# A change to a kernel

A Trainium2 kernel in Tile. Each change is traced through the code before it is run; then its result is given, and at the end why.

## The inputs

From the reference program:

~~~python
D_MODEL = 1024
BATCH = 1
SEQ = 128
DEPTH = 1
DEC_BATCH = 1
DEC_SEQ = 512
PAST_LEN = 128
GRID_W = 64
N_HEADS = 8
N_KV_HEADS = 2
HEAD_DIM = 128
KV_REP = N_HEADS // N_KV_HEADS
ATTN_W = N_HEADS * HEAD_DIM
KV_W = N_KV_HEADS * HEAD_DIM
ROPE_THETA = 10000.0
Q_BLOCK = 128
CONV_W = D_MODEL
CONV_K = 3
D_INNER = 2 * D_MODEL
SSD_HEADDIM = 64
N_SSD_HEADS = D_INNER // SSD_HEADDIM
N_SSD_GROUPS = 8
SSD_HPG = N_SSD_HEADS // N_SSD_GROUPS
D_STATE = 128
SSD_CONV_DIM = D_INNER + 2 * N_SSD_GROUPS * D_STATE
CHUNK = 128
D_FF = -(-8 * D_MODEL // 768) * 256
N_BRANCH = 3
IN_SIZES = (ATTN_W, KV_W, KV_W, CONV_W, CONV_W, CONV_W, D_INNER, SSD_CONV_DIM, 2 * N_SSD_HEADS, N_BRANCH * D_MODEL)
IN_DIM = sum(IN_SIZES)
EPS = 1e-6
kernel_name = 'hybrid_gated_attn_conv_ssd_diffusion_step'
_drawn_inputs = setup_inputs
def setup_inputs(seed: int = 0) -> dict:
    key = jax.random.key(seed)
    ks = iter(jax.random.split(key, 40))
    f32 = jnp.float32
    def nrm(shape, scale):
        return jax.random.normal(next(ks), shape, f32) * scale
    dt0 = jnp.exp(jax.random.uniform(next(ks), (DEPTH, 2, N_SSD_HEADS), f32, np.log(1e-3), np.log(1e-1)))
    return {
        'x_prompt': nrm((BATCH, SEQ, D_MODEL), 1.0),
        'x_sample': nrm((DEC_BATCH, DEC_SEQ, D_MODEL), 1.0),
        'c': nrm((DEC_BATCH, D_MODEL), 1.0),
        'cache_k': nrm((DEC_BATCH, DEPTH, PAST_LEN, N_KV_HEADS, HEAD_DIM), 1.0),
        'cache_v': nrm((DEC_BATCH, DEPTH, PAST_LEN, N_KV_HEADS, HEAD_DIM), 1.0),
        'state_ssd': nrm((DEC_BATCH, DEPTH, 2, N_SSD_HEADS, SSD_HEADDIM, D_STATE), 0.1),
        'c_ctx': nrm((D_MODEL,), 1.0),
        'ada_w': nrm((DEPTH, D_MODEL, 6 * D_MODEL), 0.5 * D_MODEL ** -0.5),
        'ada_b': nrm((DEPTH, 6 * D_MODEL), 0.02),
        'norm1_g': 1.0 + nrm((DEPTH, D_MODEL), 0.02),
        'norm2_g': 1.0 + nrm((DEPTH, D_MODEL), 0.02),
        'w_in': nrm((DEPTH, D_MODEL, IN_DIM), D_MODEL ** -0.5),
        'q_norm_g': 1.0 + nrm((DEPTH, HEAD_DIM), 0.02),
        'k_norm_g': 1.0 + nrm((DEPTH, HEAD_DIM), 0.02),
        'w_attn_o': nrm((DEPTH, ATTN_W, D_MODEL), ATTN_W ** -0.5),
        'conv_w': nrm((DEPTH, CONV_K, CONV_W), CONV_K ** -0.5),
        'w_conv_o': nrm((DEPTH, CONV_W, D_MODEL), CONV_W ** -0.5),
        'ssd_conv_w': nrm((DEPTH, CONV_K, SSD_CONV_DIM), CONV_K ** -0.5),
        'ssd_conv_b': nrm((DEPTH, SSD_CONV_DIM), 0.02),
        'ssd_dt_bias': dt0 + jnp.log(-jnp.expm1(-dt0)),
        'ssd_a_log': jnp.log(jax.random.uniform(next(ks), (DEPTH, 2, N_SSD_HEADS), f32, 1.0, 16.0)),
        'ssd_d': 1.0 + nrm((DEPTH, N_SSD_HEADS), 0.1),
        'ssd_norm_g': 1.0 + nrm((DEPTH, D_INNER), 0.02),
        'w_ssd_o': nrm((DEPTH, D_INNER, D_MODEL), D_INNER ** -0.5),
        'w_merge': nrm((DEPTH, D_MODEL, D_MODEL), D_MODEL ** -0.5),
        'ffn_w1': nrm((DEPTH, D_MODEL, 2 * D_FF), D_MODEL ** -0.5),
        'ffn_w2': nrm((DEPTH, D_FF, D_MODEL), D_FF ** -0.5),
    }
def setup_inputs(seed=0):
    import zlib
    import numpy as np
    out = dict(_drawn_inputs(seed))
    spreads = {}
    factors = {'cache_k': 8.0,
     'cache_v': 8.0,
     'state_ssd': 3.678,
     'norm2_g': 8.0,
     'q_norm_g': 8.0,
     'k_norm_g': 8.123,
     'ssd_d': 8.0,
     'ssd_norm_g': 21.422}
    for name, (base, spread) in spreads.items():
        noise = np.random.default_rng([zlib.crc32(name.encode()), seed]).standard_normal(out[name].shape)
        drawn = base * np.exp(spread * noise) if base else spread * noise
        out[name] = __import__('jax').numpy.asarray(drawn.astype(out[name].dtype))
    for name, factor in factors.items():
        out[name] = (out[name] * factor).astype(out[name].dtype)
    return out
~~~

## The kernel

This version passes the check below. Parts that the changes do not touch are left out, as marked.

~~~python
from contextlib import ExitStack, contextmanager
import numpy as np
import concourse.bass as bass
import concourse.tile as tile
from concourse import mybir
from concourse._compat import with_exitstack
F32 = mybir.dt.float32
F32R = mybir.dt.float32r
AF = mybir.ActivationFunctionType
ALU = mybir.AluOpType
AX = mybir.AxisListType
P = 128
D = 1024
KB = D // P
NLAT = 512
NCTX = 128
T = NLAT + NCTX
NT = T // P
HT = T // 2
NHEAD = 8
NKV = 2
HD = 128
NG = 8
HPG = 4
HP = 64
NS = 128
GW = HPG * HP
DFF = 2816
EPS = 1e-6
SCALE = HD ** -0.5
SEGS = ((0, NLAT), (NLAT, NCTX))
PIECES = ((0, 0, HT, 0), (1, HT, NLAT - HT, 0), (1, NLAT, NCTX, 1))
FF_PARTS = ((0, 1), (2, 3), (4, 5), (6, 7), (8, 9), (10,))
ADA_SPLIT = (1, 2)
C_ID, C_U, C_L, C_ONE, C_MF, C_MB = (i * P for i in range(6))
C_COS = 6 * P
C_SIN = C_COS + 4 * P
C_END = C_SIN + 4 * P
def f32(t):
    return t.bitcast(F32)
class Op:
    def __init__(self, hi, lo):
        self.hi, self.lo = hi, lo
    def __getitem__(self, i):
        return Op(self.hi[i], self.lo[i])
class Weights:
    def __init__(self, tiles):
        self.tiles = tiles
    def __getitem__(self, i):
        return self.tiles[i[1] // 4][i[0], i[1] % 4, i[2]]
class Quarters(Weights):
    def __getitem__(self, i):
        return self.tiles[i[1] // 4][i[0], i[2].start // P, i[1] % 4]
class PsumPool:
    def __init__(self, pool, n_acc):
        self.pool, self.n_acc = pool, n_acc
        self.tile = pool.tile
@with_exitstack
def layer_kernel(
    ctx: ExitStack,
    tc: tile.TileContext,
    consts, xF, cF, crows, cols, ada1, ada2, rows, w_dt, w_k, w_v, w_q, w_cv, w_x, w_bc, w_z,
    w_gt, w_ao, w_co, w_so, w_mg, w_f1, w_f2, cacheKT, cacheV, state,
    outF, new_k, new_v, new_s,
):
    nc = tc.nc
    pe, act, dve, pool = nc.tensor, nc.scalar, nc.vector, nc.gpsimd
    mult, add, sub = ALU.mult, ALU.add, ALU.subtract
    uid = [0]
    def nm(s):
        uid[0] += 1
        return f"{s}_{uid[0]}"
    const = ctx.enter_context(tc.tile_pool(name="const", bufs=1))
    hpool = ctx.enter_context(tc.tile_pool(name="hpool", bufs=2 * KB))
    wp = ctx.enter_context(tc.tile_pool(name="wp", bufs=2))
    fs = ctx.enter_context(tc.tile_pool(name="fs", bufs=8))
    dr = ctx.enter_context(tc.tile_pool(name="dr", bufs=1, space=bass.MemoryType.DRAM))
    def slot(p=None, tag="s", dt=F32, bufs=None):
        kw = {} if bufs is None else {"bufs": bufs}
        return (p or fs).tile([P, T], dt, tag=tag, name=nm(tag), **kw)
    cst = const.tile([P, C_COS], F32, name="cst")
    ident = cst[:, C_ID:C_ID + P]
    tri_f = cst[:, C_U:C_U + P]
    tri_b = cst[:, C_L:C_L + P]
    ones = cst[:, C_ONE:C_ONE + P]
    masks = cst[:, C_MF:C_MB + P].rearrange("p (d i) -> p d i", d=2)
    par = const.tile([P, cols.shape[1]], F32, name="par")
# ... lines 88 to 92 left out
    rws = const.tile([P, rows.shape[0]], F32, name="rws")
    gq, gk = rws[:, 0:128], rws[:, 128:256]
    dtb, alog, dskip = rws[:, 256:320], rws[:, 320:384], rws[:, 384:416]
    half = const.tile([P, 16], F32, name="half")
    dve.memset(half, -0.5)
    mod1 = const.tile([P, KB, 2, 2], F32, name="mod1")
    mod2 = const.tile([P, 32, 2], F32, name="mod2")
    A1 = const.tile([P, KB, 2], F32, name="A1")
    A2 = const.tile([P, KB, 2], F32, name="A2")
    ssq = const.tile([P, NT, NG], F32, name="ssq")
    D_o = dr.tile([NHEAD, P, T], F32, name="D_o")
    D_c = dr.tile([KB, P, T], F32, name="D_c")
    D_y = dr.tile([16, P, T], F32, name="D_y")
    D_a = dr.tile([64, T], F32, name="D_a")
    D_g = dr.tile([3 * KB, P, T], F32, name="D_g")
    psums = []
    def acc():
        return psums[-1].tile([P, 2, 512], F32, tag="acc", name=nm("acc"), bufs=psums[-1].n_acc)
    def mx():
        return psums[-1].tile([P, 512], F32, tag="mx", name=nm("mx"), bufs=8 - 2 * psums[-1].n_acc)
    @contextmanager
    def psum(n_acc):
        with tc.tile_pool(name=nm("psum"), bufs=2, space=bass.MemoryType.PSUM) as p:
            psums.append(PsumPool(p, n_acc))
            yield
            psums.pop()
    def split(hi_t, lo_t, src, scale=None):
        if scale is None:
            act.copy(hi_t, src)
            dve.tensor_tensor(lo_t, src, f32(hi_t), op=sub)
        else:
            act.mul(hi_t, src, scale)
            dve.scalar_tensor_tensor(lo_t, src, scale, f32(hi_t), op0=mult, op1=sub)
        return Op(hi_t, lo_t)
    def wtiles(shape):
        out = []
        for tag in ("wh", "wl"):
            t = wp.tile([P, 1024], F32R, tag=tag, name=nm(tag), bufs=4)
            n = int(np.prod(shape))
            names = " ".join("abc"[:len(shape)])
            out.append(t[:, :n].rearrange(f"p ({names}) -> p {names}", **dict(zip("abc", shape))))
        return Op(*out)
    def wraw(src, a, b, n=256):
        t = wp.tile([P, 4, 256], F32, tag="wr", name=nm("wr"), bufs=3)
        nc.sync.dma_start(t[:, :b - a, :n], src[:, a:b])
        return t[:, :b - a, :n]
    def wload(src, k=KB, n=256, urgent=True):
        out = []
        for a in range(0, k, 4):
            b = min(a + 4, k)
            raw, w = wraw(src, a, b, n), wtiles((b - a, n))
            with ExitStack() as pr:
                if urgent:
                    pr.enter_context(tc.high_priority())
                split(w.hi, w.lo, raw)
            out.append(w)
        return Weights(out)
    def qraw(src, a):
        t = wp.tile([P, 2, 4, P], F32, tag="wr", name=nm("wr"), bufs=3)
        nc.sync.dma_start(t, src[:, a])
        return t
    def qload(src):
        out = []
        for a in range(2):
            raw, w = qraw(src, a), wtiles((2, 4, P))
            with tc.high_priority():
                split(w.hi, w.lo, raw)
            out.append(w)
        return Quarters(out)
    def sload(src, sp):
        r0, r1 = qraw(src, 0), qraw(src, 1)
        s31, s24 = (sp.tile([P, 2, 4, P], F32, tag="ws", name=nm("ws"), bufs=2) for _ in range(2))
        w = [wtiles((2, 4, P)) for _ in range(4)]
        with tc.high_priority():
# ... lines 167 to 169 left out
            pool.tensor_tensor(s24[:, 1], s24[:, 0], r1[:, 0], op=add)
            split(w[0].hi[:, 0], w[0].lo[:, 0], r0[:, 0])
            split(w[0].hi[:, 1], w[0].lo[:, 1], s24[:, 0])
            split(w[1].hi, w[1].lo, s31)
            split(w[2].hi, w[2].lo, r1)
            split(w[3].hi[:, 0], w[3].lo[:, 0], s24[:, 1])
        return w
    def sunit(src, forms, uv, sp):
        w = sload(src, sp)
        a, b, c, d = (mx()[:, :HT] for _ in range(4))
        u, v = uv[:, 0], uv[:, 1]
        def product(out, q, form, more=False):
            for i in range(KB // 2):
                l, x = w[q // 2][:, q % 2, i], forms[form][i]
                for j, (y, z) in enumerate(((l.hi, x.hi), (l.hi, x.lo), (l.lo, x.hi))):
                    pe.matmul(out, y, z, start=not more and i == 0 and j == 0, stop=i == KB // 2 - 1 and j == 2,
                              skip_group_check=True)
        def quarters(g):
            product(a, 0, "B11")
            urgently(act.copy, u, a)
            product(b, 1, "T2")
            urgently(dve.tensor_tensor, u, u, b, op=sub)
# ... lines 192 to 194 left out
            urgently(dve.tensor_tensor, g[:, 3], v, d, op=sub)
            product(a, 4, "B21", True)
            product(c, 5, "T4", True)
            urgently(dve.tensor_tensor, g[:, 2], c, u, op=sub)
            product(d, 6, "B22", True)
            urgently(dve.tensor_tensor, g[:, 1], u, d, op=add)
            return a
        return quarters
    def half_op(p, tag, bufs=None):
        t = slot(p, tag, F32R, bufs)
        return Op(t[:, :HT], t[:, HT:])
    def sum_forms(forms, quarter, new, blocks=range(KB // 2), scratch=()):
        scratch = list(scratch)
        for n in ("T1", "T2", "T3", "T4"):
            forms.setdefault(n, [None] * 4)
        for i in blocks:
            b11, b12, b21, b22 = (quarter(n, i) for n in ("B11", "B12", "B21", "B22"))
            t12, t34 = v2(scratch.pop(0) if scratch else slot()), v2(slot())
            dve.tensor_tensor(t12[:, 0], b11, b12, op=sub)
            dve.tensor_tensor(t12[:, 1], t12[:, 0], b22, op=add)
            dve.tensor_tensor(t34[:, 0], b12, b22, op=sub)
            dve.tensor_tensor(t34[:, 1], b21, t12[:, 1], op=sub)
            for n, t in (("T1", t12[:, 0]), ("T2", t12[:, 1]), ("T3", t34[:, 0]), ("T4", t34[:, 1])):
                forms[n][i] = new()
                split(forms[n][i].hi, forms[n][i].lo, t)
    def mm3(out, l, r, start, stop):
        pe.matmul(out, l.hi, r.hi, start=start, stop=False)
        pe.matmul(out, l.hi, r.lo, start=False, stop=False)
        pe.matmul(out, l.lo, r.hi, start=False, stop=stop)
    def bank(ps, e):
        return ps[e][:, :HT] if isinstance(ps, tuple) else ps[:, e, :HT]
    def fblock(ps, w, m, b, k, halves=(0, 1), first=True, last=True, start=0):
        for i in range(start, k):
            l = w[:, i, m * P:(m + 1) * P]
            for j, (x, y) in enumerate(((l.hi, b[i].hi), (l.hi, b[i].lo), (l.lo, b[i].hi))):
                for e in halves:
                    pe.matmul(bank(ps, e), x, y[:, e * HT:(e + 1) * HT], start=first and i == 0 and j == 0,
                              stop=last and i == k - 1 and j == 2)
    def fparts(ps, w, m, n=4):
        s = KB // n
        for a in range(0, KB, s):
            fblock(ps, w, m, h, a + s, first=a == 0, last=a + s == KB, start=a)
            if a + s < KB:
                yield
    def flat(ps):
        return ps.rearrange("p a b -> p (a b)")[:, :T]
    def hv(ps):
        return ps[:, :, :HT]
    def v2(t):
        return t.rearrange("p (a b) -> p a b", a=2)
    def tblock(out, b, blk, w, n=256):
        for i in range(KB):
            mm3(out, b[i][:, blk * P:(blk + 1) * P], w[:, i, :n], i == 0, i == KB - 1)
    def rms_scale(dst, src, n, tmp_pool):
        t = tmp_pool.tile(list(src.shape), F32, tag="rms", name=nm("rms"))
        dve.tensor_scalar(t, src, 1.0 / n, EPS, op0=mult, op1=add)
        pool.tensor_tensor(dst, t, half[:src.shape[0], :src.shape[1]], op=ALU.pow)
    def rowcast(rs, parts, tmp):
        pr = acc()
        lo, hi = parts[0][0], parts[-1][0] + parts[-1][1]
        for a, n, c in parts:
            pe.matmul(flat(pr)[:, a - lo:a - lo + n], rs[:n, c:c + 1].to_broadcast([n, P]), ident[:n, :n], start=True, stop=True)
        rr = slot(tmp)
        dve.tensor_copy(rr[:, lo:hi], flat(pr)[:, :hi - lo])
        return rr
    def rstd(sq, parts, tp):
        st = acc()
        rs = tp.tile([P, len(parts)], F32, tag="rs", name=nm("rs"))
        sv = st[:, 0, :len(parts)]
        if any(n < P for _, n, _ in parts):
            dve.memset(sv, 0.0)
        for a, n, c in parts:
            pe.matmul(sv[:n, c:c + 1], sq[:, a:a + n], ones[:, 0:1], start=True, stop=True)
        rms_scale(rs, sv, D, tp)
        return rs
    def rstd_row(sq, parts, tp, tmp):
        return rowcast(rstd(sq, parts, tp), parts, tmp)
    TOKBLKS = [(t * P, P, t) for t in range(NT)]
    h = [Op(slot(hpool, "h", F32R), slot(hpool, "h", F32R)) for _ in range(KB)]
    GATES = [(br, mt) for br in range(3) for mt in range(4)]
    EARLY, PLAIN, SPARE = GATES[0], GATES[1:2], GATES[5:]
    normed = ExitStack()
    hf_pool = normed.enter_context(tc.tile_pool(name="normed", bufs=KB))
    hf = [slot(hf_pool, "hf") for _ in range(KB)]
    with tc.tile_pool(name="start", bufs=10) as sp, psum(2):
        cf = sp.tile([P, KB, 2], F32, name="cf", bufs=1)
        nc.sync.dma_start(cf, cF)
        aws = {}
        def modulation_load(k):
            aws[k] = sp.tile([P, KB, 256], F32, tag="aw", name=nm("aw"), bufs=4)
            nc.sync.dma_start(aws[k], ada1[k])
        xs = [slot(sp) for _ in range(KB)]
        for k in range(KB):
            nc.sync.dma_start(xs[k], xF[:, k, :])
            if k == 1:
                modulation_load(0)
        nc.sync.dma_start(cst, consts[:, :C_COS])
        nc.sync.dma_start(par, cols)
        modulation_load(1)
        modulation_load(2)
        th = sp.tile([P, KB, 2], F32, name="cth", bufs=1)
        act.activation(th, cf, AF.Tanh, scale=0.5)
        dve.scalar_tensor_tensor(cf, th, 1.0, cf, op0=add, op1=mult)
        dve.tensor_scalar(cf, cf, 0.5, None, op0=mult)
        cr4 = sp.tile([P, KB, 4], F32R, name="cr4", bufs=1)
        split(cr4[:, :, :2], cr4[:, :, 2:], cf)
        sq = slot(sp, "sq", bufs=3)
        act.activation(sq, xs[0], AF.Square)
        for k in range(1, KB):
            q = slot(sp, "sq", bufs=3)
            act.activation(q, xs[k], AF.Square)
            dve.tensor_tensor(sq, sq, q, op=add)
        comb = sp.tile([4, 2], F32, name="comb", bufs=1)
        dve.tensor_tensor(comb, ident[:4, :2], ident[:4, 2:4], op=add)
        rows1 = {}
        def modulation_split(k):
            aw = aws[k]
            ah = sp.tile([P, KB, 256], F32R, tag="ah", name=nm("ah"), bufs=1)
            al = sp.tile([P, KB, 256], F32R, tag="al", name=nm("al"), bufs=1)
            for i in range(0, KB, 4):
                split(ah[:, i:i + 4], al[:, i:i + 4], aw[:, i:i + 4])
            aws[k] = Op(ah, al)
        def modulation(k):
            pm, w = mx(), aws.pop(k)
            n = 4 if k in ADA_SPLIT else 2
            for i in range(KB):
                if k in ADA_SPLIT:
                    pe.matmul(pm[:n, :256], cr4[:, i, :], w.hi[:, i, :], start=i == 0, stop=False)
                    pe.matmul(pm[:n, :256], cr4[:, i, :], w.lo[:, i, :], start=False, stop=i == KB - 1)
                else:
                    pe.matmul(pm[:n, :256], cf[:, i, :], w[:, i, :], start=i == 0, stop=i == KB - 1)
            rows1[k] = sp.tile([P, 256], F32, tag="ms", name=nm("ms"), bufs=4)
            act.copy(rows1[k][:n, :], pm[:n, :256])
        def modulated(k):
            pt = mx()
            n = 4 if k in ADA_SPLIT else 2
            for e in range(2):
                pe.matmul(pt[:, 2 * e:2 * e + 2], rows1[k][:n, e * P:(e + 1) * P], comb[:n, :], start=True, stop=True)
            dve.tensor_tensor(mod1[:, k], pt[:, :4].rearrange("p (e s) -> p e s", s=2),
                              pv_["ab"][:, k:16:8].unsqueeze(2).to_broadcast([P, 2, 2]), op=add)
            dve.tensor_scalar(A1[:, k], mod1[:, k, 1], 1.0, pv_["n1"][:, k:k + 1], op0=add, op1=mult)
            dve.tensor_tensor(xs[k], xs[k], rr, op=mult)
            (a, n), (c, m) = SEGS
            act.activation(hf[k][:, a:a + n], xs[k][:, a:a + n], AF.Identity, scale=A1[:, k, 0:1], bias=mod1[:, k, 0, 0:1])
            dve.tensor_scalar(hf[k][:, c:c + m], xs[k][:, c:c + m], A1[:, k, 1:2], mod1[:, k, 0, 1:2], op0=mult, op1=add)
            split(h[k].hi, h[k].lo, hf[k])
        modulation(0)
        rs = rstd(sq, TOKBLKS, sp)
        for k in ADA_SPLIT:
            modulation_split(k)
            modulation(k)
        we = qload(w_gt[EARLY])
        for k in range(3, KB):
            modulation_load(k)
        rr = rowcast(rs, TOKBLKS, sp)
        modulation(3)
        early = [acc() for _ in range(2)]
        for k in range(KB):
            modulated(k)
            if k + 4 < KB:
                modulation(k + 4)
            for m in range(2):
                fblock(early[m], we, m, h, k + 1, first=k == 0, last=k == KB - 1, start=k)
        for m in range(2):
            g = slot()
            act.activation(v2(g), hv(early[m]), AF.Tanh, scale=0.5)
            nc.sync.dma_start(D_g[KB * EARLY[0] + 2 * EARLY[1] + m], g)
        nc.sync.dma_start(rws, rows.unsqueeze(0).to_broadcast([P, rows.shape[0]]))
    W64 = 64
    nlc = const.tile([P, NT, W64], F32, name="nlc")
    eas = const.tile([P, NT, W64], F32, name="eas")
    dte = const.tile([P, NT, W64], F32, name="dte")
    cd = const.tile([P, NT, W64], F32, name="cd")
    cw2 = const.tile([P, 128], F32, name="cw2")
    dve.tensor_scalar(cw2[:, :96], pv_["xcw"], 0.5, None, op0=mult)
    dve.tensor_scalar(cw2[:, 96:], pv_["xcb"], 0.5, None, op0=mult)
    def decays():
        N = NT * W64
        c3 = lambda x: x.rearrange("p (c n) -> p c n", n=W64)
        w = wload(w_dt, n=W64)
        ps = acc()
        for i in range(KB):
            l = w[:, i, :W64]
            for j, (x, y) in enumerate(((l.hi, h[i].hi), (l.hi, h[i].lo), (l.lo, h[i].hi))):
                for e in range(2):
                    pe.matmul(ps[:W64, e, :HT], x, y[:, e * HT:(e + 1) * HT], start=i == 0 and j == 0,
                              stop=i == KB - 1 and j == 2)
        dT = slot()
        act.copy(v2(dT)[:W64], hv(ps)[:W64])
        yield
        pd = mx()
        for t in range(NT):
            pe.transpose(pd[:, t * W64:(t + 1) * W64], dT[:W64, t * P:(t + 1) * P], ident[:W64, :W64])
        t4 = [slot() for _ in range(4)]
        v, u, s2, dt, q, acs, tot = [x[:, i * N:(i + 1) * N] for x in t4 for i in range(2)][:7]
        bc = lambda x: x.unsqueeze(1).to_broadcast([P, NT, W64])
        dve.tensor_tensor(c3(v), c3(pd[:, :N]), bc(dtb), op=add)
        dve.tensor_scalar(q, v, -1.0, None, op0=mult)
        dve.tensor_tensor(u, v, q, op=ALU.min)
        act.activation(u, u, AF.Exp)
        yield
        dve.tensor_scalar(q, u, 2.0, None, op0=add)
        dve.reciprocal(q, q)
        yield
        dve.tensor_tensor(u, u, q, op=mult)
        dve.tensor_tensor(s2, u, u, op=mult)
        n = 8
        dve.tensor_scalar(q, s2, 2.0 / (2 * n + 1), 2.0 / (2 * n - 1), op0=mult, op1=add)
        for j in range(n - 2, -1, -1):
            dve.tensor_tensor(q, q, s2, op=mult)
            dve.tensor_scalar(q, q, 2.0 / (2 * j + 1), None, op0=add)
            if j % 2 == 0:
                yield
        dve.tensor_tensor(q, q, u, op=mult)
        dve.scalar_tensor_tensor(dt, v, 0.0, q, op0=ALU.max, op1=add)
        av = const.tile([P, W64], F32, name="av")
# ... lines 411 to 413 left out
        yield
        pa = mx()
        dirs = lambda x, d: x.rearrange("p (c g d r) -> p c g d r", d=2, g=NG, c=NT)[:, :, :, d, :]
        for d, tri in ((0, tri_f), (1, tri_b)):
            for c in range(NT):
                pe.matmul(dirs(pa[:, :N], d)[:, c], tri, dirs(v, d)[:, c], start=True, stop=True)
        dve.tensor_copy(acs, pa[:, :N])
        pt = mx()
        pe.matmul(pt[:, :N], ones, v, start=True, stop=True)
        dve.tensor_copy(tot, pt[:, :N])
        yield
        flat2 = lambda x: x.rearrange("p c n -> p (c n)")
# ... lines 426 to 435 left out
        for t in range(NT):
            pe.transpose(flat(at)[:W64, t * P:(t + 1) * P], acs[:, t * W64:(t + 1) * W64], ident)
        asb = slot()
        act.copy(asb[:W64, :], flat(at)[:W64, :])
        nc.sync.dma_start(D_a, asb[:W64, :])
    def gate_proj(br, mt):
        w = qload(w_gt[br, mt])
        for m in range(2):
            g, ps = slot(), acc()
            yield from fparts(ps, w, m)
            act.activation(v2(g), hv(ps), AF.Tanh, scale=0.5)
            nc.sync.dma_start(D_g[KB * br + 2 * mt + m], g)
            yield
    def shifts(t, x, w0, w2):
        for a, n in SEGS:
            dve.scalar_tensor_tensor(t[:, a + 1:a + n], x[:, a:a + n - 1], w0, t[:, a + 1:a + n], op0=mult, op1=add)
            dve.scalar_tensor_tensor(t[:, a:a + n - 1], x[:, a + 1:a + n], w2, t[:, a:a + n - 1], op0=mult, op1=add)
    def urgently(f, *args, **kw):
        with tc.high_priority():
            return f(*args, **kw)
    def run(gen):
        for _ in gen:
            pass
    banks = ExitStack()
    banks.enter_context(psum(1))
    with tc.tile_pool(name="pj", bufs=2) as pj:
        def quads():
            return pj.tile([P, 4, HT], F32, tag="g4", name=nm("g4"), bufs=6)
        def rows_of(g):
            return g.rearrange("p q n -> p (q n)")
        forms = {"B11": [x[:, :HT] for x in h[:4]], "B12": [x[:, HT:] for x in h[:4]],
                 "B21": [x[:, :HT] for x in h[4:]], "B22": [x[:, HT:] for x in h[4:]]}
        def halves(n, i):
            e = int(n[2]) - 1
            return hf[i + 4 * (n[1] == "2")][:, e * HT:(e + 1) * HT]
        def gate_store(br, mt, g):
            for m in range(2):
                nc.sync.dma_start(D_g[KB * br + 2 * mt + m], rows_of(g)[:, m * T:(m + 1) * T])
        def plain_gate(br, mt):
            w, g = qload(w_gt[br, mt]), quads()
            for m in range(2):
                ps = mx(), mx()
                fblock(ps, w, m, h, KB)
                for e in range(2):
                    act.activation(g[:, 2 * m + e], bank(ps, e), AF.Tanh, scale=0.5)
            gate_store(br, mt, g)
        def sproj(src):
            g = quads()
            return sunit(src, forms, v2(slot(pj, "uv")), pj)(g), g
        def gate_unit(br, mt):
            a, g = sproj(w_gt[br, mt])
            act.activation(g[:, 0], a, AF.Tanh, scale=0.5)
            act.activation(g[:, 1:], g[:, 1:], AF.Tanh, scale=0.5)
            gate_store(br, mt, g)
        def conv_units(i):
            wc = pv_["cw"]
            a, u = sproj(w_cv[1, i])
            act.copy(u[:, 0], a)
            yield
            a, x = sproj(w_cv[2, i])
# ... lines 496 to 523 left out
    def spare_work():
        for x in SPARE[:-1]:
            yield from gate_proj(*x)
    spare = spare_work()
    with tc.tile_pool(name="att", bufs=2) as ap:
        cs = ap.tile([P, 8 * P], F32, name="cs", bufs=1)
# ... lines 530 to 532 left out
        NKT = T + P
        kT = [Op(ap.tile([P, NKT], F32R, name=nm("kh"), bufs=1), ap.tile([P, NKT], F32R, name=nm("kl"), bufs=1))
              for _ in range(NKV)]
        vv = Op(ap.tile([P, 6, 256], F32R, name="vh", bufs=1), ap.tile([P, 6, 256], F32R, name="vl", bufs=1))
        def heads_norm_rope(w, g, store=None, out=None):
            raw = ap.tile([P, NT, 256], F32, tag="raw", name=nm("raw"), bufs=3)
            out.append(raw)
            s = ap.tile([P, 2 * NT], F32, tag="ss", name=nm("ss"))
            r = ap.tile([P, 2 * NT], F32, tag="rr", name=nm("rr"))
            def scales(t):
                rms_scale(r[:, 2 * t:2 * t + 2], s[:, 2 * t:2 * t + 2], HD, ap)
            def norm(t):
                for j in range(2):
                    x = raw[:, t, j * P:(j + 1) * P]
                    dve.scalar_tensor_tensor(x, x, r[:, 2 * t + j:2 * t + j + 1], g, op0=mult, op1=mult)
                if store is not None and t == NT - 1:
                    nc.sync.dma_start(store, raw[:, NT - 1, :])
                if t < 4:
                    rope(t)
            def rope(t):
                x = raw[:, t, :].rearrange("p (h d) -> p h d", h=2)
                y = ap.tile([P, 2, P], F32, tag="tmp", name=nm("rot"), bufs=3)
                xv = x.rearrange("p h (i two) -> p h i two", two=2)
                yv = y.rearrange("p h (i two) -> p h i two", two=2)
                sv = sin(t).rearrange("p (i two) -> p i two", two=2)
                for e in range(2):
                    dve.tensor_tensor(yv[:, :, :, e], xv[:, :, :, 1 - e],
                                      sv[:, :, e].unsqueeze(1).to_broadcast([P, 2, 64]), op=mult)
                dve.tensor_tensor(x, x, cos(t).unsqueeze(1).to_broadcast([P, 2, P]), op=mult)
                dve.tensor_tensor(x, x, y, op=add)
            for t in range(NT):
                pq = mx()
                tblock(pq[:, :256], h, t, w)
                sq = ap.tile([P, 256], F32, tag="tmp", name=nm("sq"), bufs=3)
                act.copy(raw[:, t, :], pq[:, :256])
                for j in range(2):
                    act.activation(sq[:, j * P:(j + 1) * P], raw[:, t, j * P:(j + 1) * P], AF.Square,
# ... lines 570 to 575 left out
        def heads_T(raw, j, pieces):
            pt = acc()
            for t in range(NT):
                pe.transpose(flat(pt)[:, t * P:(t + 1) * P], raw[:, t, j * P:(j + 1) * P], ident)
            for dst, a, n in pieces:
                urgently(split, dst.hi, dst.lo, flat(pt)[:, a:a + n])
        gqs = ap.tile([P, P], F32, name="gqs", bufs=1)
        dve.tensor_scalar(gqs, gq, SCALE, None, op0=mult)
        kraw = []
        run(heads_norm_rope(wload(w_k), gk, new_k, kraw))
        wv = wload(w_v, urgent=False)
        for t in range(NT):
            pq = mx()
            tblock(pq[:, :256], h, t, wv)
            split(vv.hi[:, t, :], vv.lo[:, t, :], pq[:, :256])
            if t == NT - 1:
                vo = ap.tile([P, 256], F32, tag="tmp", name="vo", bufs=3)
                dve.tensor_copy(vo, pq[:, :256])
                nc.sync.dma_start(new_v, vo)
        cv = ap.tile([P, 256], F32, tag="tmp", name="cv", bufs=3)
        nc.sync.dma_start(cv, cacheV)
        split(vv.hi[:, 5, :], vv.lo[:, 5, :], cv)
        def scores(head, qT, qb):
            g = head // (NHEAD // NKV)
# ... lines 600 to 602 left out
            m = ap.tile([P, 4], F32, tag="m", name=nm("m"), bufs=4)
            if qb < 4:
                nk = T
                for l, r, first, last in ((q.hi, kT[g].hi, True, False), (q.hi, kT[g].lo, False, False),
                                          (q.lo, kT[g].hi, False, True)):
                    for e in range(2):
                        pe.matmul(ps[:, e, :HT], l, r[:, P + e * HT:P + (e + 1) * HT], start=first, stop=last)
                sc, po, ax = hv(ps), v2(pr), AX.XY
            else:
                nk = P
                mm3(ps[:, 0, :P], q, kT[g][:, :P], True, True)
                sc, po, ax = ps[:, 0, :P], pr[:, :P], AX.X
            urgently(dve.tensor_reduce, m[:, 0:1], sc, op=ALU.max, axis=ax, negate=True)
            urgently(act.activation, po, sc, AF.Exp, bias=m[:, 0:1], accum_out=m[:, 1:2])
            urgently(dve.reciprocal, m[:, 2:3], m[:, 1:2])
            urgently(dve.tensor_scalar, pr[:, :nk], pr[:, :nk], m[:, 2:3], None, op0=mult)
            return pr[:, :nk]
        def probs_T(pr):
            pt = acc()
            for i in range(pr.shape[1] // P):
                pe.transpose(flat(pt)[:, i * P:(i + 1) * P], pr[:, i * P:(i + 1) * P], ident)
            return flat(pt)[:, :pr.shape[1]]
        class Head:
            def __init__(self, head, qT):
                self.head, self.qT, self.g = head, qT, head // (NHEAD // NKV)
            def score(self, qb):
                self.pr = getattr(self, "pr", {})
                self.pr[qb] = scores(self.head, self.qT, qb)
            def turn(self, qb):
                pt = probs_T(self.pr.pop(qb))
                if qb == 4:
                    self.cT = Op(ap.tile([P, P], F32R, tag="cTh", name=nm("cTh"), bufs=1),
                                 ap.tile([P, P], F32R, tag="cTl", name=nm("cTl"), bufs=1))
                    urgently(split, self.cT.hi, self.cT.lo, pt)
                    return
                if qb % 2 == 0:
                    self.pT = getattr(self, "pT", {})
                    self.pT[qb // 2] = Op(ap.tile([P, NT, 256], F32R, tag="pTh", name=nm("pTh")),
                                 ap.tile([P, NT, 256], F32R, tag="pTl", name=nm("pTl")))
                i, pT = qb % 2, self.pT[qb // 2]
                urgently(split, pT.hi[:, :, i * P:(i + 1) * P], pT.lo[:, :, i * P:(i + 1) * P],
                      pt.rearrange("p (s q) -> p s q", q=P))
            def values(self, qb):
                v = vv[:, :, self.g * HD:(self.g + 1) * HD]
                if qb == 1:
                    self.ob = slot()
                if qb < 4:
                    if qb % 2:
                        pT, po = self.pT.pop(qb // 2), mx()
                        for s in range(NT):
                            mm3(po[:, :2 * P], v[:, s if s < 4 else 5, :], pT[:, s, :], s == 0, s == NT - 1)
                        act.copy(self.ob[:, (qb - 1) * P:(qb + 1) * P], po[:, :2 * P])
                else:
                    pc = mx()
                    mm3(pc[:, :P], v[:, 4, :], self.cT, True, True)
                    act.copy(self.ob[:, NLAT:], pc[:, :P])
                    nc.sync.dma_start(D_o[self.head], self.ob)
        def q_T(raw, j):
            qT = Op(slot(ap, "qh", F32R, 3), slot(ap, "ql", F32R, 3))
            heads_T(raw, j, ((qT, 0, T),))
            return qT
        def keys_T(j):
            heads_T(kraw[0], j, ((kT[j][:, P:P + NLAT], 0, NLAT), (kT[j][:, :P], NLAT, P)))
            ck = ap.tile([P, P], F32, tag="ck", name=nm("ck"), bufs=1)
            nc.sync.dma_start(ck, cacheKT[j])
            split(kT[j].hi[:, T:], kT[j].lo[:, T:], ck)
        raws = {i: [] for i in range(4)}
        def queries(i):
            return heads_norm_rope(wload(w_q[i]), gqs, None, raws[i])
# ... lines 672 to 680 left out
        def between():
            for i in (2, 3):
                for _ in queries(i):
                    yield
                    yield
            while True:
                yield
        fill = between()
# ... lines 689 to 708 left out
    with tc.tile_pool(name="ssd", bufs=2) as gp, psum(2):
        def group_proj(g, out):
            for wsrc, names in ((w_x[g], ("x0", "x1")), (w_bc[g], ("B", "C"))):
                w = wload(wsrc)
                for m, name in enumerate(names):
                    blk = 2 * g + m if name[0] == "x" else (16 + g if name == "B" else 24 + g)
                    ps = acc()
                    yield from fparts(ps, w, m, 2)
                    xr, t, th = slot(), slot(gp, name), slot()
                    act.copy(v2(xr), hv(ps))
                    act.activation(v2(t), hv(ps), AF.Identity, bias=cw2[:, 96 + blk:97 + blk],
                                   scale=cw2[:, 3 * blk + 1:3 * blk + 2])
# ... lines 721 to 726 left out
            zs = out["z"] = gp.tile([P, NT, GW], F32, tag="zs", name=nm("zs"))
            for t in range(NT):
                pz = mx()
                tblock(pz[:, :GW], h, t, w)
                th = gp.tile([P, GW], F32, tag="zt", name=nm("zt"))
# ... lines 732 to 734 left out
        def heads(t):
            return t.rearrange("p (r q) -> p r q", q=HP)
        class Group:
            def __init__(self, g, b):
                self.g, self.b = g, b
                self.xb = gp.tile([P, NT, 3 * P], F32, tag="xb", name=nm("xb"))
                self.pv = gp.tile([P, 4, 2, GW], F32, tag="pv", name=nm("pv"))
                nc.sync.dma_start(self.pv[:, 0, 0, :], state[g, :, 0, :])
                nc.sync.dma_start(self.pv[:, 3, 1, :], state[g, :, 1, :])
                self.xw = {}
            def turn(self, c):
                pt, xb, g8 = mx(), self.xb, 8 * self.g
                for i, n in enumerate(("x0", "x1", "B")):
                    pe.transpose(pt[:, i * P:(i + 1) * P], self.b[n][:, c * P:(c + 1) * P], ident)
                act.copy(xb[:, c, :], pt[:, :3 * P])
                d0, d1 = rng.get(c, (0, 2))
                nd = d1 - d0
                self.xw[c] = gp.tile([P, 2, GW], F32, tag="xw", name=nm("xw"), bufs=4)
# ... lines 753 to 758 left out
        def group_scan(this):
            g, b, xb, pv, xw, turn = this.g, this.b, this.xb, this.pv, this.xw, this.turn
            g8 = 8 * g
            ms, ys = {}, {}
            def state_of(c):
                d0, d1 = rng.get(c, (0, 2))
                ps = mx()
                pe.matmul(ps[:, d0 * GW:d1 * GW], xb[:, c, GW:], xw.pop(c)[:, d0:d1, :], start=True, stop=True)
                return ps
            def carry(d, c, ps):
                o = c + 1 if d == 0 else c - 1
                dve.tensor_tensor(heads(pv[:, o, d, :]), heads(pv[:, c, d, :]),
                                  cd[:, c, g8 + 4 * d:g8 + 4 * d + 4].unsqueeze(2).to_broadcast([P, HPG, HP]), op=mult)
                dve.tensor_tensor(pv[:, o, d, :], pv[:, o, d, :], ps[:, d * GW:(d + 1) * GW], op=add)
            def weights(c):
                tok = slice(c * P, (c + 1) * P)
                rw = gp.tile([P, 2, HPG, P], F32, tag="rw", name=nm("rw"))
# ... lines 776 to 780 left out
                ex = gp.tile([P, 2, HPG, P], F32, tag="ex", name=nm("ex"))
# ... lines 782 to 785 left out
                M = gp.tile([P, HPG * P], F32, tag="M", name=nm("M")).rearrange("p (r i) -> p r i", i=P)
                dve.tensor_tensor(M, ex[:, 0], ex[:, 1], op=add)
                pm = mx()
                pe.matmul(pm[:, :P], b["B"][:, tok], b["C"][:, tok], start=True, stop=True)
                dve.tensor_tensor(M, M, pm[:, :P].unsqueeze(1).to_broadcast([P, HPG, P]), op=mult)
                ms[c] = M
            def outputs(c):
                tok = slice(c * P, (c + 1) * P)
                M = ms.pop(c)
                py = mx()
                if c < 4:
                    pf = mx()
                    pe.matmul(pf, b["C"][:, tok], pv[:, c, :, :], start=True, stop=True)
                    t = gp.tile([P, 2 * GW], F32, tag="xw", name=nm("yo"), bufs=4)
                    dve.tensor_tensor(heads(t), heads(pf), eas[:, c, g8:g8 + 8].unsqueeze(2).to_broadcast([P, 8, HP]),
                                      op=mult)
                for r in range(HPG):
                    q = slice(r * HP, (r + 1) * HP)
                    pe.matmul(py[:, q], M[:, r, :], xb[:, c, q], start=True, stop=True)
                y = ys[c] = gp.tile([P, GW], F32, tag="y", name=nm("y"), bufs=3)
                dve.tensor_tensor(heads(y), heads(xb[:, c, :GW]),
# ... lines 807 to 812 left out
                jk = gp.tile([P, GW], F32, tag="zt", name=nm("jk"))
                act.activation(jk, y, AF.Square, accum_out=ssq[:, c, g:g + 1])
            def turn_back(c):
                y = ys.pop(c)
                pt = mx()
                for m in range(2):
                    pe.transpose(pt[:, m * P:(m + 1) * P], y[:, m * P:(m + 1) * P], ident)
                for m in range(2):
                    act.mul(yF[m][:, c * P:(c + 1) * P], pt[:, m * P:(m + 1) * P],
                            pv_["sg"][:, 2 * g + m:2 * g + m + 1])
            weights(4)
            yield
            ps = state_of(4)
            so = gp.tile([P, 2 * GW], F32, tag="M", name=nm("so"))
            act.copy(so, ps)
            nc.sync.dma_start(new_s[g], so)
            carry(0, 0, state_of(0))
# ... lines 830 to 864 left out
        def begin(g, b):
            this = Group(g, b)
            this.turn(4)
            this.turn(0)
            return this
        PARTS = (1, 1, 1, 2, 2, 2, 2, 1, 1)
# ... lines 871 to 873 left out
        for g in range(NG):
            nb, ahead = {}, None
            other = group_proj(g + 1, nb) if g + 1 < NG else spare
            for n, _ in enumerate(group_scan(this)):
                for _ in range(PARTS[n] if g + 1 < NG else 3):
                    next(other, None)
                if g + 1 == NG:
# ... lines 881 to 888 left out
    ph = ctx.enter_context(tc.tile_pool(name="ph", bufs=27))
    pt2 = ctx.enter_context(tc.tile_pool(name="pt2", bufs=2))
    modulation_pool = ExitStack()
    mo = modulation_pool.enter_context(tc.tile_pool(name="mo", bufs=2))
    banks = ExitStack()
    banks.enter_context(psum(4))
    def split_slots(raw, pl, scale=None, tag="s"):
        return split(slot(pl, tag, F32R), slot(pl, tag, F32R), raw, scale)
    def load_op(src, pl, tag="s", raw=None):
        if raw is None:
            raw = slot(ph, "raw", bufs=3)
            nc.sync.dma_start(raw, src)
        return split_slots(raw, pl, tag=tag)
    HD2 = D // 2
    mp = mo.tile([P, 2, 32, 2], F32, name="mp", bufs=1)
    def modulate():
        for q in range(2):
            cr = mo.tile([P, 2, HD2], F32, tag="cr", name=nm("cr"), bufs=1)
            nc.sync.dma_start(cr, crows[:, q * HD2:(q + 1) * HD2].unsqueeze(0).to_broadcast([P, 2, HD2]))
            for s in range(2):
                t = mo.tile([P, HD2], F32, tag="jk", name=nm("ct"), bufs=1)
                act.activation(t, cr[:, s, :], AF.Tanh, scale=0.5)
                dve.scalar_tensor_tensor(cr[:, s, :], t, 1.0, cr[:, s, :], op0=add, op1=mult)
            for m in range(32):
                aw = mo.tile([P, HD2], F32, tag="aw", name=nm("aw"), bufs=4)
                jk = mo.tile([P, HD2], F32, tag="jk", name=nm("jk"), bufs=1)
                nc.sync.dma_start(aw, ada2[m, :, q * HD2:(q + 1) * HD2])
                for s in range(2):
                    dve.tensor_tensor_reduce(jk, aw, cr[:, s, :], 0.5, 0.0, op0=mult,
                                             op1=add, accum_out=mp[:, q, m, s:s + 1])
                yield
# ... lines 920 to 924 left out
    def mod_step(n):
        for _ in range(n):
            next(mods, None)
    s8 = pt2.tile([P, NT], F32, name="s8")
    dve.tensor_reduce(s8, ssq, op=add, axis=AX.X)
    r8 = pt2.tile([P, NT], F32, name="r8")
# ... lines 931 to 933 left out
    def load_set(i):
        src, k0 = sets[i][:2]
        return [load_op(src[k0 + k], *((hpool, "h") if i % 2 else (ph, "s")), raw0.pop(0) if raw0 else None)
                for k in range(KB)]
    order = [(i, mt) for i in range(2) for mt in range(4)]
# ... lines 939 to 941 left out
    def gates_of(br, k):
        if (br, k) not in gates:
            gates[br, k] = slot()
            nc.sync.dma_start(gates[br, k], D_g[KB * br + k])
    def merge_op(k):
        mops[k] = split_slots(merged[k], ph, 0.5)
    mops = [None] * KB
    for n, (i, mt) in enumerate(order):
# ... lines 950 to 958 left out
        for m in range(2):
# ... lines 960 to 971 left out
            elif i == 1:
                dve.scalar_tensor_tensor(v2(gs), v2(gs), 1.0, hv(ps), op0=add, op1=mult)
            else:
                mg = slot(ph)
                dve.scalar_tensor_tensor(v2(mg), v2(gs), 1.0, hv(ps), op0=add, op1=mult)
# ... lines 977 to 986 left out
    ff = ctx.enter_context(tc.tile_pool(name="ff", bufs=2))
    def quads():
        return ff.tile([P, 4, HT], F32, tag="g4", name=nm("g4"), bufs=4)
# ... lines 990 to 994 left out
    BLKS = ([(0, P, 0), (P, P, 1), (2 * P, HT - 2 * P, 2)], [(HT, P, 0), (HT + P, P, 1), (HT + 2 * P, HT - 2 * P, 2)])
    def gated_add(dst, ps, gcol, k, halves):
        for e, a, n, s in PIECES:
            if e in halves:
                dve.scalar_tensor_tensor(dst[:, a:a + n], bank(ps, e)[:, a - e * HT:a - e * HT + n], gcol[:, k, s:s + 1],
                                         dst[:, a:a + n], op0=mult, op1=add)
    def merge_half(e):
        sl = slice(e * HT, (e + 1) * HT)
        sq = slot(ph)
        for mt in range(4):
            w = wload(w_mg[mt])
            for m in range(2):
# ... lines 1007 to 1009 left out
                gated_add(x1[k], ps, g1, k, (e,))
                q = slot() if k else sq
                act.activation(q[:, sl], x1[k][:, sl], AF.Square)
                if k:
                    dve.tensor_tensor(sq[:, sl], sq[:, sl], q[:, sl], op=add)
                yield sq if k == KB - 1 else None
    forms = {}
    hf = {}
    def norm_half(e, rs):
        rr = rowcast(rs, BLKS[e], fs)
        names = ("B11", "B21") if e == 0 else ("B12", "B22")
        for n in names:
            hf[n], forms[n] = quads(), [None] * 4
        for i in range(KB // 2):
            for n, k in zip(names, (i, i + 4)):
# ... lines 1025 to 1030 left out
                forms[n][i] = half_op(hpool, "h")
                split(forms[n][i].hi, forms[n][i].lo, y)
    def plain_half(ps, w, m, e):
        for i in range(KB):
            l, x = w[:, i, m * P:(m + 1) * P], forms[("B11", "B21", "B12", "B22")[2 * e + i // 4]][i % 4]
            for j, (y, z) in enumerate(((l.hi, x.hi), (l.hi, x.lo), (l.lo, x.hi))):
                pe.matmul(ps[:, e, :HT], y, z, start=i == 0 and j == 0, stop=i == KB - 1 and j == 2)
    aops = {}
    def hidden(i, raws):
        aops[i] = [split_slots(t, fs) for t in raws]
# ... lines 1041 to 1058 left out
    def sums(*blocks):
        sum_forms(forms, lambda n, i: hf[n][:, i], lambda: half_op(ph, "s"), blocks, tanhs)
    sums(0, 1)
    for n, (w, m) in enumerate(((wg, 0), (wg, 1), (wu, 0), (wu, 1))):
        plain_half(pss[n], w, m, 1)
        ps = hv(pss[n])
        if n < 2:
# ... lines 1066 to 1068 left out
            urgently(dve.scalar_tensor_tensor, ths[n], v2(tanhs[n]), 1.0, ps, op0=add, op1=mult)
        else:
            urgently(dve.scalar_tensor_tensor, ths[n - 2], ths[n - 2], 0.5, ps, op0=mult, op1=mult)
        if n == 1:
# ... lines 1073 to 1084 left out
    def ff_gate(i):
        g, th = quads(), quads()
        uv = v2(slot(ph))
        a = sunit(w_f1[0, i], forms, uv, ff)(g)
        act.activation(th[:, 0], a, AF.Tanh, scale=0.5)
        act.activation(th[:, 1:], g[:, 1:], AF.Tanh, scale=0.5)
        dve.scalar_tensor_tensor(th[:, 0], th[:, 0], 1.0, a, op0=add, op1=mult)
        dve.scalar_tensor_tensor(th[:, 1:], th[:, 1:], 1.0, g[:, 1:], op0=add, op1=mult)
        return th
    def ff_up(i, th):
        g = quads()
        uv = v2(slot(ph))
        a = sunit(w_f1[1, i], forms, uv, ff)(g)
        dve.scalar_tensor_tensor(th[:, 0], th[:, 0], 0.5, a, op0=mult, op1=mult)
        dve.scalar_tensor_tensor(th[:, 1:], th[:, 1:], 0.5, g[:, 1:], op0=mult, op1=mult)
        t = th.rearrange("p q n -> p (q n)")
        hidden(i, (t[:, :T], t[:, T:]))
    def ff_down(part):
        units = FF_PARTS[part]
        nb, ops = 2 * len(units), [o for i in units for o in aops.pop(i)]
        for mt in range(4):
            w = wload(w_f2[mt, :, 2 * units[0]:2 * units[0] + nb, :], k=nb)
            for m in range(2):
                k = 2 * mt + m
                ps = mx(), mx()
                fblock(ps, w, m, ops, nb)
                gated_add(x1[k], ps, g2, k, (0, 1))
                if part == len(FF_PARTS) - 1:
                    nc.sync.dma_start(outF[k], x1[k])
# ... lines 1114 to 1143 left out
def _wt(w, n=256):
    k, m = w.shape
    return np.ascontiguousarray(w.reshape(k // P, P, m // n, n).transpose(2, 1, 0, 3))
def _quarters(w):
    t = _wt(w)
    return t.reshape(*t.shape[:2], 2, 4, 2, P).transpose(0, 1, 2, 4, 3, 5)
def _colblk(v):
    return np.ascontiguousarray(v.reshape(-1, P).T)
_INS = ["consts", "xF", "cF", "crows", "cols", "ada1", "ada2", "rows", "w_dt", "w_k", "w_v", "w_q", "w_cv", "w_x",
        "w_bc", "w_z", "w_gt", "w_ao", "w_co", "w_so", "w_mg", "w_f1", "w_f2", "cacheKT", "cacheV", "state"]
_OUTS = [((KB, P, T), "float32"), ((P, 256), "float32"), ((P, 256), "float32"), ((NG, P, 2 * GW), "float32")]
# ... lines 1155 to 1200 left out
def kernel(**inputs):
    import concourse.bacc as bacc
    from concourse.bass_utils import run_bass_kernel_spmd
    nc = bacc.Bacc("TRN2", target_bir_lowering=False, num_devices=1, dynamic_dma_scratch_size=1024)
    arrays, args = {}, []
    for name, arr in _layout(inputs).items():
        arrays[f"in_{name}_dram"] = arr
        args.append(nc.dram_tensor(f"in_{name}_dram", arr.shape, mybir.dt.from_np(arr.dtype), kind="ExternalInput").ap())
    for i, (shape, dtype) in enumerate(_OUTS):
        args.append(nc.dram_tensor(f"out_{i}_dram", shape, mybir.dt.from_np(np.dtype(dtype)), kind="ExternalOutput").ap())
# ... lines 1211 to 1223 left out
~~~

## The check

Each version is built for the chip and then run in the instruction-level simulator with its race detector on. The run must end, and the outputs must be finite and agree with the reference within bounds. A version can fail by a data race, a semaphore race, a deadlock, NaN or inf, wrong values, a read of memory that it has not written, or a refusal by the build. The simulator fills memory that was never written with NaN and refuses most reads of bytes that still belong to an earlier tile. Tile gives a tile its slot at its first write; tiles of one tag take their slots in the order in which the code first writes them, while other ready work may be reordered; a deadlock over slots is found when the kernel is built.

## Change 1, to the kernel above

~~~diff
--- before.py
+++ after.py
@@ -325,7 +325,7 @@
                     pe.matmul(pm[:n, :256], cf[:, i, :], w[:, i, :], start=i == 0, stop=i == KB - 1)
             rows1[k] = sp.tile([P, 256], F32, tag="ms", name=nm("ms"), bufs=4)
             act.copy(rows1[k][:n, :], pm[:n, :256])
-        def modulated(k):
+        def factors(k):
             pt = mx()
             n = 4 if k in ADA_SPLIT else 2
             for e in range(2):
@@ -333,6 +333,7 @@
             dve.tensor_tensor(mod1[:, k], pt[:, :4].rearrange("p (e s) -> p e s", s=2),
                               pv_["ab"][:, k:16:8].unsqueeze(2).to_broadcast([P, 2, 2]), op=add)
             dve.tensor_scalar(A1[:, k], mod1[:, k, 1], 1.0, pv_["n1"][:, k:k + 1], op0=add, op1=mult)
+        def modulated(k):
             dve.tensor_tensor(xs[k], xs[k], rr, op=mult)
             (a, n), (c, m) = SEGS
             act.activation(hf[k][:, a:a + n], xs[k][:, a:a + n], AF.Identity, scale=A1[:, k, 0:1], bias=mod1[:, k, 0, 0:1])
@@ -343,18 +344,24 @@
         for k in ADA_SPLIT:
             modulation_split(k)
             modulation(k)
+            factors(k - 1)
         we = qload(w_gt[EARLY])
         for k in range(3, KB):
             modulation_load(k)
         rr = rowcast(rs, TOKBLKS, sp)
-        modulation(3)
+        for k in range(3, 6):
+            modulation(k)
+            factors(k - 1)
         early = [acc() for _ in range(2)]
         for k in range(KB):
             modulated(k)
-            if k + 4 < KB:
-                modulation(k + 4)
+        for k in range(KB):
             for m in range(2):
                 fblock(early[m], we, m, h, k + 1, first=k == 0, last=k == KB - 1, start=k)
+            if k + 6 < KB:
+                modulation(k + 6)
+            if k + 5 < KB:
+                factors(k + 5)
         for m in range(2):
             g = slot()
             act.activation(v2(g), hv(early[m]), AF.Tanh, scale=0.5)
~~~

### Trace

1. The diff, hunk by hunk.
 - Hunk 1 renames the head of `modulated(k)` to `factors(k)`. It covers `pt = mx()`, two matmuls from `rows1[k]` and `comb`, and the writes of `mod1[:, k]` and `A1[:, k]`.
 - Hunk 2 starts a new `modulated(k)` at `dve.tensor_tensor(xs[k], xs[k], rr, op=mult)`. This part reads `A1[:, k]` and `mod1[:, k, 0]`, and writes `hf[k]` and `h[k]`.
 - Hunk 3 adds `factors(k - 1)` to the `ADA_SPLIT` loop and replaces `modulation(3)` by a loop over 3, 4, 5 with `factors(k - 1)`. It then runs all eight `modulated(k)` in their own loop. The matmul loop carries `modulation(k + 6)` and `factors(k + 5)`. Tags touched include `mx`, `ms`, `aw` and `acc`.

2. Closure names. `factors` uses `n`, `pt`, `rows1`, `comb`, `mod1`, `A1` and `pv_`, and sets its own `n = 4 if k in ADA_SPLIT else 2`. `modulated` gets its `n` from `(a, n), (c, m) = SEGS`, as a local. `rr` is assigned before the first `modulated` call. `comb` is written before `factors(0)` by `dve.tensor_tensor(comb, ident[:4, :2], ident[:4, 2:4], op=add)`. No name is missing.

3. Order of the row products. `modulation(0)` runs first. In the `ADA_SPLIT` loop, k=1 gives `modulation(1)` then `factors(0)`, and k=2 gives `modulation(2)` then `factors(1)`. The loop over 3, 4, 5 gives `modulation(3)`, `factors(2)`, `modulation(4)`, `factors(3)`, `modulation(5)`, `factors(4)`. Each `factors(j)` reads `rows1[j]`, which `act.copy(rows1[k][:n, :], pm[:n, :256])` wrote earlier for k=j. This part is sound.

4. Can the `ms` tag, with `bufs=4`, block? `rows1` 0 to 3 take four slots. `rows1[4]` needs the slot of `rows1[0]`, whose last reader is `factors(0)`, already issued. `rows1[5]` follows `factors(1)`; `rows1[6]` at k=0 of the last loop follows `factors(2)`; `rows1[7]` follows `factors(3)`. No cycle arises.

5. Can the `aw` tag, `bufs=4`, block? Loads 0, 1, 2 and 3 fill it. Load 4 reuses the slot of 0, read by `modulation(0)`. Loads 5 and 6 reuse those of 1 and 2, last read by `modulation_split`. Load 7 reuses slot 3, released by `modulation(3)`, whose own load precedes load 7 on the same queue. `modulation(3)` needs `aws[3]`, `cf` and an `mx` slot, none of which depends on load 7. It closes.

6. PSUM. `psum(2)` gives `acc` two tiles of two banks and `mx` `8 - 2 * 2 = 4` tiles of one bank, eight banks in all. The `acc` tiles of `rstd` and `rowcast` are evacuated by `rms_scale` and `dve.tensor_copy(rr[:, lo:hi], ...)` before `early` reuses them. `early` holds two `acc` tiles to the end, and no other `acc()` occurs inside the block after that. Each `mx` tile has its reader (`act.copy` or the `mod1` add) in the same call. The column writes `pt[:, 2 * e:2 * e + 2]` each carry `start=True` and do not accumulate, so bits cleared by the second leave the first's data in place. The Trainium skill's PSUM page states that such a start clears bits and not data.

7. Now the move of `modulated`. Which trips have their factors ready? The code runs `for k in range(KB): modulated(k)` with `KB = 8`, directly after `early` is made. At that point steps 3 and 4 give `factors(0)` through `factors(4)` only.
 - Trip k=0: reads `A1[:, 0, 0:1]` and `mod1[:, 0, 0, 0:1]`, written by `factors(0)`.
 - Trip k=4: reads `A1[:, 4, ...]`, written by `factors(4)`. Sound.
 - Trip k=5: reads `A1[:, 5, 0:1]` as `scale` and `mod1[:, 5, 0, 0:1]` as `bias`. `factors(5)` has not been called.
 - Trip k=7, the last: reads `A1[:, 7, ...]`; `factors(7)` has not been called, and `modulation(7)` has not either.

8. Where are those factors made? In the following loop: at k=0 `factors(k + 5)` is `factors(5)`, at k=1 `factors(6)`, at k=2 `factors(7)`. At k=3 the guard `k + 5 < KB` is false. So all eight are eventually written, but 5, 6 and 7 come after the reads in code order.

9. Could the scheduler hoist `factors(5)` ahead of `modulated(5)`? Dependencies follow the traced order. The read of `A1[:, 5]` is traced first and the write second, so the edge is write-after-read: the write waits for the read. Reordering of ready work therefore cannot repair it. Neither `high_priority` nor any manual edge is applied to these calls.

10. Could an earlier statement have filled these bytes? `mod1` and `A1` are allocated by `const.tile([P, KB, 2, 2], ...)` and `const.tile([P, KB, 2], ...)`. The only printed writes before this point are `dve.tensor_tensor(mod1[:, k], ...)` and `dve.tensor_scalar(A1[:, k], ...)` inside `factors`, one k at a time. The only memset shown near them is `dve.memset(half, -0.5)`, on another tile. Lines 88 to 92 are left out, but they stand before both allocations and so cannot name these tiles. The `const` pool is opened first with `bufs=1`, each tile under its own name, so no earlier tile of the kernel stood there.

11. What does the read give? Columns 5, 6 and 7 of `A1` and `mod1` hold the simulator's fill for unwritten memory. The tiles already have slots, since `factors(0)` wrote them first, so no wait on a slot arises and the build has no cycle. `act.activation(hf[5][...], ..., scale=A1[:, 5, 0:1], bias=mod1[:, 5, 0, 0:1])` reads them as pointer operands, and `dve.tensor_scalar(hf[5][:, c:c + m], ..., A1[:, 5, 1:2], mod1[:, 5, 0, 1:2], ...)` does the same for the context segment. If the run went on, the NaN would pass to `hf[5]`, then by `split` to `h[5]`, and through `fblock` to `early`.

12. Remaining place: `fblock(early[m], we, m, h, k + 1, ..., start=k)` processes block k alone, with `first` at k=0 and `last` at k=7. All `h[k]` are written before it. Interleaved `mx` matmuls use other banks, so the open groups in `early` keep their bits. This place is sound.

13. Weighing. One fault exists and it is certain on every schedule: `modulated(5)`, `modulated(6)` and `modulated(7)` read factor columns that no instruction has yet written. No race on these columns precedes it, since the order read-then-write is enforced, and steps 4, 5 and 11 found no cycle. The fault is an unwritten read at its root; a NaN on the way is its consequence and the nearest alternative label. The forecast is a failure by a read of memory never written.

Verdict before the run: it reads memory that it has not written, or goes out of bounds (chance of passing: 2 in 100).

### Result

The version read memory that it had not written, or went out of bounds.

~~~text
RuntimeError: Attempt to read data for sbuf tensor A1_76 (id: 12) accessed memory that's uninitialized
~~~

## Trying a fix

Step 7 found this fault: the message's `A1_76` is the tile `A1`, whose columns 5, 6 and 7 are still unwritten when the moved loop reaches `modulated(5)`. The repair must trace each `modulated(k)` after `factors(k)` and before block k's matmuls.

~~~diff
--- before.py
+++ after.py
@@ -354,5 +354,5 @@
             factors(k - 1)
         early = [acc() for _ in range(2)]
-        for k in range(KB):
+        for k in range(5):
             modulated(k)
         for k in range(KB):
@@ -363,4 +363,5 @@
             if k + 5 < KB:
                 factors(k + 5)
+                modulated(k + 5)
         for m in range(2):
             g = slot()
~~~

`modulated(0)` to `modulated(4)` now follow `factors(0)` to `factors(4)`. Blocks 5, 6 and 7 follow their factors in trips 0, 1 and 2, before `fblock` needs them in trips 5, 6 and 7. No tile or count is added; `ms` slots are reused only after their readers. The interleaved `mx` products use other banks than `early`. The small remaining risk is a second fault hidden behind the first, and a pass is likely. Chance of passing: 93 in 100.

The patched version passed the check.

The pass confirms that tracing 5, 6 and 7 behind their factors is enough in the simulator; the patched version was not run on a chip. The patch cures the fault. It gives up a small part of the change: `modulated(5)` to `modulated(7)` no longer stand ahead of every `early` matmul. Making all factors before the eight-trip loop would mend it too, but would lose the row products interleaved with the matmuls.

## Why change 1 failed

The message reports an unwritten read, and the code shows the order behind it: a read traced ahead of its only write gets the unwritten bytes, since Tile makes the later write wait for the read. In the first kernel the lines that write `mod1[:, k]` and `A1[:, k]` stood inside `modulated(k)`, just above the reads. A chip would be harmed too (not run): the code leaves leftover SBUF bytes as scale and bias of three of the eight feature blocks.

The trace in hindsight. The forecast was right. Step 7 decided it, listing which factors exist when the `modulated` loop starts; step 8 placed the late writes and step 9 showed that reordering cannot rescue the reads. Step 10 rested partly on lines 88 to 92, left out, and argued from their place ahead of both allocations; the message agrees for `A1`. It does not name `mod1`, whose unwritten columns follow from the code alone. The failing version got through the build, where a deadlock over slots is found, so the slots of steps 4 and 5 had already held there; its run stopped too early to test the banks of steps 6 and 12 to the end. The patched version keeps the order of those row products and matmuls, and its pass supports all four.

To carry over. When a function is cut into a producer half and a consumer half and one is hoisted into its own loop, check for every trip of the consumer, not just its first, that the producer of the index it reads has been called before it.
